# Tail of the output stage: sum of squares for the final RMS norm, and the split of the output write-back

A Trainium2 kernel in raw Bass, reviewed for correctness before it was run.

## The reference

~~~python
import jax, jax.numpy as jnp
from jax import lax
import numpy as np
D_MODEL = 2048
BATCH = 1
SEQ = 256
DEPTH = 1
DEC_BATCH = 8
DEC_SEQ = 1
PAST_LEN = 2048
PAGE_SIZE = 128
D_POOL = D_MODEL // 2
POOL_WINDOWS = (2, 4, 8, 16)
POOL_GROUPS = len(POOL_WINDOWS)
POOL_GROUP_DIM = D_POOL // POOL_GROUPS
POOL_BUF = max(POOL_WINDOWS) - 1
N_HEADS = 8
HEAD_DK = D_MODEL // 16
HEAD_DV = D_MODEL // 8
D_QK = N_HEADS * HEAD_DK
D_V = N_HEADS * HEAD_DV
CHUNK = 128
ROPE_BASE = 10000.0
EPS = 1e-6
D_IN = 2 * D_POOL + 2 * D_QK + 2 * D_V
SPLITS = (D_POOL, 2 * D_POOL, 2 * D_POOL + D_QK, 2 * D_POOL + 2 * D_QK, 2 * D_POOL + 2 * D_QK + D_V)
kernel_name = 'pool_retention_gated_hybrid_step'
def rmsnorm(x, g):
    xf = x.astype(jnp.float32)
    xf = xf * lax.rsqrt(jnp.mean(xf * xf, axis=-1, keepdims=True) + EPS)
    return xf * g.astype(jnp.float32)
def rotary(x, start):
    T = x.shape[1]
    half = HEAD_DK // 2
    inv = ROPE_BASE ** (-jnp.arange(half, dtype=jnp.float32) / half)
    pos = start + jnp.arange(T, dtype=jnp.float32)
    ang = pos[:, None] * inv[None, :]
    cos = jnp.cos(ang)[None, :, None, :]
    sin = jnp.sin(ang)[None, :, None, :]
    x1, x2 = x[..., :half], x[..., half:]
    return jnp.concatenate([x1 * cos - x2 * sin, x1 * sin + x2 * cos], axis=-1)
def pool_mixer(xa, buf, start, pool_w, pool_scale):
    B, T, _ = xa.shape
    P = POOL_BUF
    ext = jnp.concatenate([buf.astype(jnp.float32), xa.astype(jnp.float32)], axis=1)
    cs = jnp.concatenate([jnp.zeros((B, 1, D_POOL), jnp.float32), jnp.cumsum(ext, axis=1)], axis=1)
    pos = start + jnp.arange(T)
    outs = []
    for g, w in enumerate(POOL_WINDOWS):
        sl = slice(g * POOL_GROUP_DIM, (g + 1) * POOL_GROUP_DIM)
        win = cs[:, P + 1:P + 1 + T, sl] - cs[:, P + 1 - w:P + 1 - w + T, sl]
        cnt = jnp.minimum(pos + 1, w).astype(jnp.float32)[None, :, None]
        outs.append(win / cnt - ext[:, P:, sl])
    pooled = jnp.stack(outs, axis=2)
    mixed = jnp.einsum('btgc,gcd->btgd', pooled, pool_w).reshape(B, T, D_POOL) * pool_scale
    return mixed, ext[:, -POOL_BUF:]
def retention(q, k, v, S0):
    B, H, T, _ = q.shape
    C = min(CHUNK, T)
    NC = T // C
    lg = jnp.log1p(-jnp.power(2.0, -5.0 - jnp.arange(N_HEADS, dtype=jnp.float32)))
    idx = jnp.arange(C, dtype=jnp.float32)
    diff = idx[:, None] - idx[None, :]
    dmask = jnp.where(diff[None] >= 0, jnp.exp(jnp.maximum(diff, 0.0)[None] * lg[:, None, None]), 0.0)
    q_dec = jnp.exp((idx + 1.0)[None, :] * lg[:, None])[..., None]
    k_dec = jnp.exp((C - 1.0 - idx)[None, :] * lg[:, None])[..., None]
    chunk_dec = jnp.exp(C * lg)[:, None, None]
    def to_chunks(a):
        return jnp.moveaxis(a.reshape(B, H, NC, C, a.shape[-1]), 2, 0)
    def step(S, inp):
        qc, kc, vc = inp
        scores = jnp.einsum('bhld,bhmd->bhlm', qc, kc) * dmask
        o = jnp.einsum('bhlm,bhmv->bhlv', scores, vc) + jnp.einsum('bhld,bhdv->bhlv', qc * q_dec, S)
        S = chunk_dec * S + jnp.einsum('bhld,bhlv->bhdv', kc * k_dec, vc)
        return S, o
    S, o = lax.scan(step, S0, (to_chunks(q), to_chunks(k), to_chunks(v)))
    o = jnp.moveaxis(o, 0, 2).reshape(B, H, T, HEAD_DV)
    return o, S
def mixer_layer(x, c, buf, S0, start, ada_w, ada_b, g_pre, g_post, w_in, pool_w, pool_scale,
                gn_g, w_a_proj, w_b_proj, w_merge, b_merge, w_out):
    B, T, _ = x.shape
    mod = jax.nn.silu(c.astype(jnp.float32)) @ ada_w + ada_b
    shift, scale, gate = jnp.split(mod, 3, axis=-1)
    h = rmsnorm(x, g_pre) * (1.0 + scale[:, None]) + shift[:, None]
    z = h @ w_in
    a_x, a_g, q, k, v, b_g = jnp.split(z, SPLITS, axis=-1)
    y_a, new_buf = pool_mixer(a_x, buf, start, pool_w, pool_scale)
    y_a = y_a * jax.nn.silu(a_g)
    q = rotary(q.reshape(B, T, N_HEADS, HEAD_DK), start)
    k = rotary(k.reshape(B, T, N_HEADS, HEAD_DK), start) * (HEAD_DK ** -0.5)
    v = v.reshape(B, T, N_HEADS, HEAD_DV)
    o, S = retention(q.transpose(0, 2, 1, 3), k.transpose(0, 2, 1, 3), v.transpose(0, 2, 1, 3),
                     S0.astype(jnp.float32))
    o = o.transpose(0, 2, 1, 3)
    mu = jnp.mean(o, axis=-1, keepdims=True)
    var = jnp.mean(jnp.square(o - mu), axis=-1, keepdims=True)
    o = (o - mu) * lax.rsqrt(var + EPS) * gn_g
    y_b = o.reshape(B, T, D_V) * jax.nn.silu(b_g)
    ya = y_a @ w_a_proj
    yb = y_b @ w_b_proj
    gates = jax.nn.sigmoid(h @ w_merge + b_merge)
    g_a, g_b = jnp.split(gates, 2, axis=-1)
    out = rmsnorm((g_a * ya + g_b * yb) @ w_out, g_post)
    y = x.astype(jnp.float32) + gate[:, None] * out
    return y.astype(x.dtype), new_buf.astype(buf.dtype), S.astype(S0.dtype)
def setup_inputs(seed: int = 0) -> dict:
    key = jax.random.key(seed)
    ks = jax.random.split(key, 20)
    f32 = jnp.float32
    nrm = lambda k, shape, s: jax.random.normal(k, shape, f32) * s
    D = D_MODEL
    return {
        'x_prompt': nrm(ks[0], (BATCH, SEQ, D), 1.0),
        'x_sample': nrm(ks[1], (DEC_BATCH, DEC_SEQ, D), 1.0),
        'state_pool': nrm(ks[2], (DEPTH, DEC_BATCH, POOL_BUF, D_POOL), 1.0),
        'state_ret': nrm(ks[3], (DEPTH, DEC_BATCH, N_HEADS, HEAD_DK, HEAD_DV), 0.5),
        'c_prompt': nrm(ks[4], (BATCH, D), 1.0),
        'c_sample': nrm(ks[5], (DEC_BATCH, D), 1.0),
        'ada_w': nrm(ks[6], (DEPTH, D, 3 * D), 0.5 * D ** -0.5),
        'ada_b': nrm(ks[7], (DEPTH, 3 * D), 0.02),
        'g_pre': 1.0 + nrm(ks[8], (DEPTH, D), 0.02),
        'g_post': 1.0 + nrm(ks[9], (DEPTH, D), 0.02),
        'w_in': nrm(ks[10], (DEPTH, D, D_IN), D ** -0.5),
        'pool_w': nrm(ks[11], (DEPTH, POOL_GROUPS, POOL_GROUP_DIM, POOL_GROUP_DIM), POOL_GROUP_DIM ** -0.5),
        'pool_scale': 1.0 + nrm(ks[12], (DEPTH, D_POOL), 0.02),
        'gn_g': 1.0 + nrm(ks[13], (DEPTH, N_HEADS, HEAD_DV), 0.02),
        'w_a_proj': nrm(ks[14], (DEPTH, D_POOL, D), D_POOL ** -0.5),
        'w_b_proj': nrm(ks[15], (DEPTH, D_V, D), D_V ** -0.5),
        'w_merge': nrm(ks[16], (DEPTH, D, 2 * D), D ** -0.5),
        'b_merge': nrm(ks[17], (DEPTH, 2 * D), 0.02),
        'w_out': nrm(ks[18], (DEPTH, D, D), D ** -0.5),
    }
def reference(x_prompt, x_sample, state_pool, state_ret, c_prompt, c_sample, ada_w, ada_b, g_pre, g_post,
              w_in, pool_w, pool_scale, gn_g, w_a_proj, w_b_proj, w_merge, b_merge, w_out):
    xp, xs = x_prompt, x_sample
    pool_p, ret_p, pool_s, ret_s = [], [], [], []
    for l in range(DEPTH):
        params = (ada_w[l], ada_b[l], g_pre[l], g_post[l], w_in[l], pool_w[l], pool_scale[l], gn_g[l],
                  w_a_proj[l], w_b_proj[l], w_merge[l], b_merge[l], w_out[l])
        buf0 = jnp.zeros((xp.shape[0], POOL_BUF, D_POOL), state_pool.dtype)
        S00 = jnp.zeros((xp.shape[0], N_HEADS, HEAD_DK, HEAD_DV), state_ret.dtype)
        xp, bp, sp = mixer_layer(xp, c_prompt, buf0, S00, 0, *params)
        xs, bs, ss = mixer_layer(xs, c_sample, state_pool[l], state_ret[l], PAST_LEN, *params)
        pool_p.append(bp)
        ret_p.append(sp)
        pool_s.append(bs)
        ret_s.append(ss)
    new_pool_prompt = jnp.stack(pool_p, axis=0)
    new_ret_prompt = jnp.stack(ret_p, axis=0)
    new_pool_sample = jnp.stack(pool_s, axis=0)
    new_ret_sample = jnp.stack(ret_s, axis=0)
    return (xp, xs, new_pool_prompt, new_ret_prompt, new_pool_sample, new_ret_sample)
_drawn_inputs = setup_inputs
def setup_inputs(seed=0):
    import zlib
    import numpy as np
    out = dict(_drawn_inputs(seed))
    spreads = {}
    factors = {'g_post': 8.0, 'pool_scale': 8.0, 'gn_g': 8.0, 'b_merge': 8.0}
    for name, (base, spread) in spreads.items():
        noise = np.random.default_rng([zlib.crc32(name.encode()), seed]).standard_normal(out[name].shape)
        drawn = base * np.exp(spread * noise) if base else spread * noise
        out[name] = __import__('jax').numpy.asarray(drawn.astype(out[name].dtype))
    for name, factor in factors.items():
        out[name] = (out[name] * factor).astype(out[name].dtype)
    return out
~~~

## The kernel before

This version passed the check below.

Parts that the change does not touch are left out, as marked.

~~~python
import numpy as np
import concourse.bass as bass
from concourse import mybir
from contextlib import ExitStack
D_MODEL = 2048
TP = 256
TS = 8
NT = TP + TS
KT = D_MODEL // 128
NC = 1 + TS
D_POOL = D_MODEL // 2
WINDOWS = (2, 4, 8, 16)
POOL_BUF = max(WINDOWS) - 1
H = 8
DK = D_MODEL // 16
DV = D_MODEL // 8
PAST_LEN = 2048
EPS = 1e-6
UNIT = KT * 128
AW = 256
V_GPRE, V_GPOST, V_ADAB, V_BMERGE, V_PSCALE = 0, 16, 32, 80, 112
V_N = 120
HC_KD0, HC_KD1, HC_GAMMA, HC_GN = TP, TP + 1, TP + 2, TP + 3
HC_N = TP + 5
Y_DVE, Y_POOL = ((0, 4), (4, 8), (8, 10), (10, 11)), ((11, 14), (14, 16))
U3_FIRST = 4
def outs(a, c, after_ya=False):
    i = 6 * a + c
    if not isinstance(a, int):
        return i + (9 if after_ya else 1)
    return i + 1 if i < 64 else (64 + 2 * (i - 63) if i < 72 else i + 9)
def build(nc, stream, ada0, ada1, xT, cT, vec, headc, trig, ident_in, ident2_in, sel_in, cnt_in, poolw, spool,
          sret, yT, npool_p, npool_s, nret_p, nret_s):
    f32, f32r = mybir.dt.float32, mybir.dt.float32r
    ALU, ACT, AX = mybir.AluOpType, mybir.ActivationFunctionType, mybir.AxisListType
    ctx = ExitStack()
    with ctx:
        def sb(name, shape, dt=f32, stack=ctx):
            return stack.enter_context(nc.sbuf_tensor(name, shape, dt))
        def sem(name):
            return ctx.enter_context(nc.semaphore(name))
        with ExitStack() as start:
            unit3_lo = sb("unit3_lo", [128, UNIT], f32r, start)
        raw = sb("raw", [128, 3, UNIT])
        w_hi = sb("w_hi", [128, 3, UNIT], f32r)
        w_lo = sb("w_lo", [128, 2, UNIT], f32r)
        h_hi = sb("h_hi", [128, KT, NT], f32r)
        h_lo = sb("h_lo", [128, KT, NT], f32r)
        cpad = sb("cpad", [128, KT, 32])
# ... lines 50 to 53 left out
        ident2 = sb("ident2", [128, 64])
        ones = sb("ones", [128, 128])
        sel = sb("sel", [128, NC])
        eps_t = sb("eps_t", [128, 1])
# ... lines 58 to 112 left out
        gate_ring = sb("gate_ring", [128, 2, UNIT], f32, late)
        sig_a = sb("sig_a", [128, NT], f32, late)
        sig_b = sb("sig_b", [128, NT], f32, late)
        yb_out = sb("yb_out", [128, NT], f32, late)
        m_f = sb("m_f", [128, NT], f32, late)
        late.close()
        h_f = v_t
        q_raw, q_swap, q_cos = work[:, 0, 0:NT], work[:, 1, 0:NT], work[:, 2, 0:NT]
        pooled, pool_w, sil_a, ya_f = v_t, v_nat, qk_t, trig_t
        banks = [ctx.enter_context(nc.psum_tensor(f"bank{n}", [128, 512], f32)) for n in range(8)]
        P = banks[0:2]
        TR, TV, SC, O0, O1, ST = banks[2:8]
        const_in = sem("const_in")
        x_in = sem("x_in")
# ... lines 127 to 134 left out
        x_sq, x_sum, x_ms, x_std, x_rstd, xn_ready = (sem("x_sq"), sem("x_sum"), sem("x_ms"), sem("x_std"),
                                                      sem("x_rstd"), sem("xn_ready"))
        hs_mul = sem("hs_mul")
        head_in, state_in, state_out, sp_out = sem("head_in"), sem("state_in"), sem("state_out"), sem("sp_out")
        rot_mul, rotated, qpad_ready = sem("rot_mul"), sem("rotated"), sem("qpad_ready")
        vs_hi_ready, vs_lo_ready, diag_ready = sem("vs_hi_ready"), sem("vs_lo_ready"), sem("diag_ready")
        step_a, step_b, step_c0, step_c1, step_d, step_e = (sem(f"step_{x}") for x in ("a", "b", "c0", "c1", "d", "e"))
        vnat_ready, kd_ready, scm_ready = sem("vnat_ready"), sem("kd_ready"), sem("scm_ready")
        o_ready, sp_ready, s_scaled, s_new, os_ready = sem("o_ready"), sem("sp_ready"), sem("s_scaled"), sem("s_new"), sem("os_ready")
        vmean_ready, vcen_ready, osmean_ready, oscen_ready = (sem("vmean_ready"), sem("vcen_ready"), sem("osmean_ready"),
                                                              sem("oscen_ready"))
        o_samples, sq_ready, sqs_ready = sem("o_samples"), sem("sq_ready"), sem("sqs_ready")
        std_ready, rstd_ready, ynorm_ready, yf_ready, yhi_ready, ylo_ready, gn_saved = (
            sem("std_ready"), sem("rstd_ready"), sem("ynorm_ready"), sem("yf_ready"), sem("yhi_ready"), sem("ylo_ready"), sem("gn_saved"))
        spool_in, poolw_in, spool_out = sem("spool_in"), sem("poolw_in"), sem("spool_out")
        exts_old, win_ready, win_step, wins_ready = sem("exts_old"), sem("win_ready"), sem("win_step"), sem("wins_ready")
        head_cols, pooled_ready, pool_mm = sem("head_cols"), sem("pooled_ready"), sem("pool_mm")
        yaf_ready, yahi_ready, yalo_ready, npool_ready, ppool_ready, ppool_out = (
            sem("yaf_ready"), sem("yahi_ready"), sem("yalo_ready"), sem("npool_ready"), sem("ppool_ready"), sem("ppool_out"))
        gate_loaded = [sem(f"gate_loaded{s}") for s in range(2)]
        gate_used, gpart_ready, gsel_done, gbias_ready, gate_ready = (
            sem("gate_used"), sem("gpart_ready"), sem("gsel_done"), sem("gbias_ready"), sem("gate_ready"))
        merge_mul, mf_ready, mhi_ready, mlo_ready = (
            sem("merge_mul"), sem("mf_ready"), sem("mhi_ready"), sem("mlo_ready"))
        out_sq, out_acc, out_gated, out_ms, out_std, out_rstd = (
            sem("out_sq"), sem("out_acc"), sem("out_gated"), sem("out_ms"), sem("out_std"), sem("out_rstd"))
        x_again, y_scaled, y_ready, y_out = sem("x_again"), sem("y_scaled"), sem("y_ready"), sem("y_out")
        y_scaled_p, y_ready_p = sem("y_scaled_p"), sem("y_ready_p")
        EARLY_HI = [w_hi[:, 0, :], w_hi[:, 1, :], w_hi[:, 2, :], unit3_hi[:, :], unit4[:, 0, :]]
        EARLY_LO = [w_lo[:, 0, :], w_lo[:, 1, :], diag[:, :, :, :].rearrange("p b q n -> p (b q n)"), unit3_lo[:, :],
                    unit4[:, 1, :]]
        EARLY_BANK = [P[0], P[1], O1, ST, P[0]]
        x_late = raw[:, :, :].rearrange("p s n -> p (s n)")[:, 0:KT * NT].rearrange("p (k t) -> p k t", k=KT)
        block = ctx.enter_context(nc.Block())
        @block.sync
        def _(sp):
            def load(a, c):
                i = 6 * a + c
                if not isinstance(a, int) or i >= 3:
                    sp.wait_ge(lo_ready, i - 2)
                if isinstance(a, int) and i == 6:
                    sp.wait_ge(proj_done, 4)
                sp.dma_start(raw[:, c % 3, :], stream[i]).then_inc(raw_loaded[c % 3], 16)
            sp.dma_start(c_in[:, :, :], cT).then_inc(const_in, 16)
            sp.dma_start(vecs[:, :], vec).then_inc(const_in, 16)
            sp.dma_start(ident[:, :], ident_in).then_inc(const_in, 16)
            sp.dma_start(sel[:, :], sel_in).then_inc(const_in, 16)
            sp.dma_start(ident2[:, :], ident2_in).then_inc(const_in, 16)
            sp.dma_start(x_t[:, :, :], xT).then_inc(x_in, 16)
            for s in range(4):
# ... lines 185 to 224 left out
            for i in range(51, 75):
                g, r = divmod(i - 51, 4)
                if g < 4 and r == 2:
# ... lines 228 to 230 left out
                    if g == 0:
                        sp.wait_ge(step_b, H)
                    else:
                        sp.wait_ge(pool_mm, g)
                    sp.dma_start(pool_w[:, :], poolw[g]).then_inc(poolw_in, 16)
# ... lines 236 to 242 left out
                    sp.dma_start(npool_p, npp_t[:, :, :]).then_inc(ppool_out, 16)
                load(8, i - 48)
            sp.wait_ge(ylo_ready, H)
            sp.wait_ge(yalo_ready, 4)
            sp.wait_ge(state_out, 16 * H)
            sp.wait_ge(sp_out, 16 * H)
            sp.wait_ge(spool_out, 64)
            sp.wait_ge(ppool_out, 16)
            for s in range(2):
                sp.dma_start(gate_ring[:, s, :], ada1[s]).then_inc(gate_loaded[s], 16)
            with sp.Fori(0, 7) as it:
                for c in range(6):
                    load(12 + it, c + 3)
                    if c in (4, 5):
                        s = c - 4
                        sp.wait_ge(gate_used, 2 * it + s + 1)
                        sp.dma_start(gate_ring[:, s, :], ada1[2 * it + 2 + s]).then_inc(gate_loaded[s], 16)
            for c in range(6):
                load(19, c + 3)
            for i in range(123, 136):
                load(20, i - 120)
            sp.wait_ge(lo_ready, 136)
            sp.dma_start(x_late, xT).then_inc(x_again, 16)
            for q in range(len(Y_DVE)):
                if q < len(Y_POOL):
                    sp.wait_ge(y_ready_p, q + 1)
                    k0, k1 = Y_POOL[q]
                    sp.dma_start(yT[:, k0:k1, :], ya_out[:, k0:k1, :]).then_inc(y_out, 16)
                sp.wait_ge(y_ready, q + 1)
                k0, k1 = Y_DVE[q]
                sp.dma_start(yT[:, k0:k1, :], ya_out[:, k0:k1, :]).then_inc(y_out, 16)
            sp.wait_ge(y_out, 16 * (len(Y_DVE) + len(Y_POOL)))
        @block.tensor
        def _(pe):
            def ada_unit(bank, w, half):
                for k in range(8):
                    j = k % 4
                    mm = pe.matmul(bank[32 * j:32 * j + 32, 0:AW], cpad[:, 8 * half + k, :],
                                   w[:, AW * k:AW * k + AW], start=(half == 0 and k < 4),
                                   stop=(half == 1 and k >= 4), tile_position=(0, 32 * j))
                return mm
            def select(bank, kind):
                for t in range(2):
                    col = (2 * kind + t) * 16
                    mm = pe.matmul(bank[:, col:col + NC], part[:, kind, 128 * t:128 * t + 128], sel[:, :],
                                   start=True, stop=True)
                return mm
            def sum_up(out, wh, wl, hi, lo, ks, depth=KT):
                for k in ks:
                    cols = slice(128 * k, 128 * k + 128)
                    pe.matmul(out, wh[:, cols], hi[:, k, :], start=(k == 0), stop=False)
                    pe.matmul(out, wh[:, cols], lo[:, k, :], start=False, stop=False)
                    mm = pe.matmul(out, wl[:, cols], hi[:, k, :], start=False, stop=(k == depth - 1))
                return mm
            def products(c, par, hi, lo, ks, depth=KT, m=0):
                at = m * depth * 128
                return sum_up(P[par][:, 0:NT], w_hi[:, c % 3, at:UNIT], w_lo[:, c % 2, at:UNIT], hi, lo, ks, depth)
            def early_products(i, ks):
                return sum_up(EARLY_BANK[i][:, 0:NT], EARLY_HI[i], EARLY_LO[i], h_hi, h_lo, ks)
            def project(a, c, hi, lo, depth=KT, parts=1, after_ya=False, last=None):
                i = 6 * a + c
                pe.wait_ge(lo_ready, i + 1)
                first = outs(a, c, after_ya) - parts
                for m in range(parts):
                    par = (c + m) % 2 if parts == 1 else m % 2
                    if isinstance(a, int) and i == 5:
                        pe.wait_ge(taken, 2)
                    elif not isinstance(a, int) or first + m >= 2:
                        pe.wait_ge(taken, first + m - 1)
                    if last and m == 0:
                        products(c, par, hi, lo, range(last[0]), depth, m)
                        pe.wait_ge(last[1], last[2])
                        products(c, par, hi, lo, range(last[0], depth), depth, m).then_inc(proj_done, 1)
                    else:
                        products(c, par, hi, lo, range(depth), depth, m).then_inc(proj_done, 1)
            pe.wait_ge(const_in, 80)
# ... lines 319 to 334 left out
            pe.wait_ge(x_sum, KT // 2)
            pe.matmul(O0[:, 0:NT], ones[:, :], osum[:, :], start=True, stop=True).then_inc(x_ms, 1)
            ada_pair(0)
            pe.wait_ge(lo_ready, 2)
# ... lines 339 to 372 left out
            def a_step(h):
# ... lines 374 to 385 left out
                pe.matmul(SC[:, 0:256], k[:, 0:128], q[:, 0:256], start=True, stop=True)
                pe.matmul(SC[:, 256:384], k[:, 128:256], q[:, 128:256], start=True, stop=True).then_inc(step_a, 1)
            def spread_v(n, bank):
                return pe.matmul(bank[:, :], ones_r[:, :], diag[:, 2 * n:2 * n + 2, :, :].rearrange("p b q n -> p (b q n)"),
# ... lines 390 to 428 left out
            def e_step(g):
                pe.wait_ge(sqs_ready, g + 1)
                pe.matmul(O0[:, 0:NT], ones[:, :], osum[:, :], start=True, stop=True).then_inc(step_e, 1)
            def head(h, first=False):
                for c in range(6):
                    if not (first and c < 5):
# ... lines 435 to 441 left out
            pe.wait_ge(const_ready, 3)
            head(0, first=True)
            with pe.Fori(1, H) as h:
                head(h)
# ... lines 446 to 460 left out
            for u in range(8):
                project(8, 16 + u, ya_hi, ya_lo, depth=8, parts=2, last=(6, yalo_ready, 4) if u == 0 else None)
            pe.wait_ge(ylo_ready, H)
            pe.wait_ge(yaf_ready, 8)
            def merge(it, first=False):
                a = 12 + it
                for c in range(6):
                    if c % 3 < 2:
                        project(a, c, h_hi, h_lo, after_ya=True)
                    else:
                        project(a, c, yb_hi, yb_lo, after_ya=True)
                    if c in (1, 3):
                        s = (c - 1) // 2
                        pe.wait_ge(gate_loaded[s], 16 * it + 16)
                        if s == 0 and not first:
                            pe.wait_ge(gpart_ready, it)
                        ada_unit(TR, gate_ring[:, s, :], s).then_inc(gate_used, 1)
                    if c == 5:
                        pe.wait_ge(gpart_ready, it + 1)
                        if not first:
                            pe.wait_ge(gbias_ready, it)
                        select(SC, 0).then_inc(gsel_done, 1)
            merge(0, first=True)
            with pe.Fori(1, 8) as it:
                merge(it)
            pe.wait_ge(mlo_ready, KT - 1)
            for c in range(6):
                project(20, c, m_hi, m_lo, last=(KT - 1, mlo_ready, KT) if c == 0 else None)
            for c in range(6):
                project(21, c, m_hi, m_lo)
            for c in range(4):
                project(22, c, m_hi, m_lo)
            pe.wait_ge(out_acc, KT)
            pe.matmul(O0[:, 0:NT], ones[:, :], sig_b[:, :], start=True, stop=True).then_inc(out_ms, 1)
        @block.scalar
        def _(act):
            def split(a, c, after_ya=False):
                i = 6 * a + c
                act.wait_ge(raw_loaded[c % 3], 16 * (2 * a + c // 3) + 16)
                hi = w_hi[:, c % 3, :]
                if isinstance(a, int) and i < 5:
                    hi = EARLY_HI[i]
                    if i == 4:
                        act.wait_ge(ada_used, 29)
                elif not isinstance(a, int):
                    act.wait_ge(proj_done, outs(a, c - 3, after_ya))
                else:
                    act.wait_ge(proj_done, outs(0, i - 3))
                act.activation(hi, raw[:, c % 3, :], ACT.Copy).then_inc(hi_ready, 1)
            act.wait_ge(const_in, 80)
            act.wait_ge(c_zero, 1)
            act.activation(cpad[:, :, 0:NC], c_in[:, :, :], ACT.Silu).then_inc(c_ready, 1)
            act.wait_ge(const_ready, 2)
            act.activation(ones_r[:, :], ones[:, :], ACT.Copy).then_inc(const_ready, 1)
            act.wait_ge(x_in, 16)
            for n in range(KT // 2):
                if n >= 2:
                    act.wait_ge(x_sum, n - 1)
                act.activation((sq_t, bg_t)[n % 2][:, :, :], x_t[:, 2 * n:2 * n + 2, :], ACT.Square).then_inc(x_sq, 1)
            def ada_copy(p):
                for kind in range(2):
                    act.wait_ge(ada_used, 4 * p + 2 * kind + 2)
                    if not (isinstance(p, int) and p == 0):
                        act.wait_ge(sel_done, 2 * p - 1 + kind)
                    act.activation(part[:, kind, :], (TR, TV)[kind][:, 0:AW], ACT.Copy).then_inc(part_ready, 1)
# ... lines 526 to 528 left out
            act.wait_ge(x_ms, 1)
            act.activation(rstd[:, :], O0[:, 0:NT], ACT.Sqrt, bias=eps_t[:, :], scale=1.0 / D_MODEL).then_inc(x_std, 1)
            ada_copy(0)
            split_h(0)
# ... lines 533 to 544 left out
            def evac_qk(h, c):
                act.wait_ge(proj_done, 6 * h + c + 1)
                if not (isinstance(h, int) and 2 * h + c == 0):
                    act.wait_ge(rotated, 2 * h + c)
                bank = P[c % 2]
# ... lines 550 to 552 left out
            def evac_v(h, t, bank):
                act.wait_ge(proj_done, 6 * h + t + 3)
                if not (isinstance(h, int) and h == 0):
                    act.wait_ge(step_a, h)
                    act.wait_ge(vs_lo_ready, h)
# ... lines 558 to 576 left out
            def square_root(g):
                act.wait_ge(step_e, g + 1)
                act.activation(rstd[:, :], O0[:, 0:NT], ACT.Sqrt, bias=eps_t[:, :], scale=1.0 / DV).then_inc(std_ready, 1)
            def y_hi(g):
                act.wait_ge(yf_ready, 2 * g + 2)
                act.activation(yb_hi[:, bass.ds(2 * g, 2), :], o_t[:, :, :], ACT.Copy).then_inc(yhi_ready, 1)
            def evac_b(h):
                act.wait_ge(step_b, h + 1)
                if not (isinstance(h, int) and h == 0):
                    act.wait_ge(ylo_ready, h)
                    act.wait_ge(sp_out, 16 * h)
                act.activation(o_t[:, 0, 0:TP], O0[:, 0:TP], ACT.Copy).then_inc(o_ready, 1)
                act.activation(o_t[:, 1, 0:TP], O1[:, 0:TP], ACT.Copy).then_inc(o_ready, 1)
                act.activation(sp_t[:, :], ST[:, 0:DV], ACT.Copy).then_inc(sp_ready, 1)
            def head(h, first=False):
                evac_qk(h, 0)
                split(h, 5 if first else 3)
# ... lines 594 to 628 left out
            for g in range(4):
# ... lines 630 to 648 left out
                for t in range(2):
                    act.wait_ge(proj_done, 51 + 4 * g + t)
                    if g == 0:
                        act.wait_ge(s_new, 4 * H)
                        act.wait_ge(qpad_ready, H)
                    else:
                        act.wait_ge(yaf_ready, 2 * g)
                    act.activation(sil_a[:, t, :], P[t][:, 0:NT], ACT.Silu).then_inc(taken, 1)
# ... lines 657 to 671 left out
            def merge_hi(n):
                act.wait_ge(mf_ready, n + 1)
                act.activation(m_hi[:, bass.ds(n, 1), :], m_f[:, :].unsqueeze(1), ACT.Copy).then_inc(mhi_ready, 1)
            def merge(it, first=False):
                a = 12 + it
                for c in range(6):
                    j, n = c % 3, 2 * it + c // 3
                    act.wait_ge(proj_done, 81 + 6 * it + c)
                    if not (first and c < 3):
                        act.wait_ge(mf_ready, n)
                    bank = P[c % 2][:, 0:NT]
                    if j == 0:
                        act.activation(sig_a[:, :], bank, ACT.Sigmoid, bias=vecs[:, bass.ds(V_BMERGE + n, 1)]).then_inc(taken, 1)
                    elif j == 1:
                        act.activation(sig_b[:, :], bank, ACT.Sigmoid, bias=vecs[:, bass.ds(V_BMERGE + 16 + n, 1)]).then_inc(taken, 1)
                    else:
                        act.activation(yb_out[:, :], bank, ACT.Copy).then_inc(taken, 1)
                    if j == 0 and not (first and c == 0):
                        merge_hi(n - 1)
                    split(a, c + 3, after_ya=True)
                    if c == 4:
                        act.wait_ge(gate_used, 2 * it + 2)
                        act.activation(part[:, 0, :], TR[:, 0:AW], ACT.Copy).then_inc(gpart_ready, 1)
            merge(0, first=True)
            with act.Fori(1, 8) as it:
                merge(it)
            merge_hi(KT - 1)
            act.activation(eps_sqrt[:, :], eps_t[:, :], ACT.Sqrt)
            def out_tile(a, n, c):
                act.wait_ge(proj_done, 129 + n)
                act.activation(ya_out[:, bass.ds(n, 1), :], P[c % 2][:, 0:NT].unsqueeze(1), ACT.Copy).then_inc(taken, 1)
                if isinstance(a, int) and 6 * a + c + 3 >= 136:
                    return
                split(a, c + 3, after_ya=True)
            with act.Fori(0, 2) as m:
                for c in range(6):
                    out_tile(20 + m, 6 * m + c, c)
            for c in range(4):
                out_tile(22, 12 + c, c)
            act.wait_ge(out_ms, 1)
            act.activation(sig_a[:, :], O0[:, 0:NT], ACT.Sqrt, bias=eps_t[:, :], scale=1.0 / D_MODEL).then_inc(out_std, 1)
        @block.gpsimd
        def _(pool):
            def spread(h):
                v = v_parts[:, :, :].bitcast(f32).rearrange("p q b -> p b q").unsqueeze(3)
                pool.tensor_tensor(diag[:, :, :, :], ident2[:, :].unsqueeze(1).unsqueeze(1).to_broadcast([128, TS, 4, 64]),
                                   v.to_broadcast([128, TS, 4, 64]), ALU.mult).then_inc(diag_ready, 1)
            def squares(g):
                pool.wait_ge(o_ready, 2 * g + 2)
                pool.wait_ge(o_samples, g + 1)
                pool.tensor_tensor(sq_t[:, :, :], o_t[:, :, :], o_t[:, :, :], ALU.mult).then_inc(sq_ready, 1)
                pool.wait_ge(sq_ready, g + 1)
                if not (isinstance(g, int) and g == 0):
                    pool.wait_ge(step_e, g)
                pool.tensor_tensor(osum[:, :], sq_t[:, 0, :], sq_t[:, 1, :], ALU.add).then_inc(sqs_ready, 1)
            def head(h, first=False):
                if not first:
                    squares(h - 1)
# ... lines 730 to 732 left out
            pool.wait_ge(const_in, 80)
            head(0, first=True)
            head(1)
            with pool.Fori(2, H) as h:
# ... lines 737 to 752 left out
            for g in range(1, 4):
                windows(g)
            pool.wait_ge(out_rstd, 1)
            pool.wait_ge(out_gated, 2 * KT)
            pool.wait_ge(x_again, 16)
            for q, (k0, k1) in enumerate(Y_POOL):
                y = ya_out[:, k0:k1, :]
                pool.tensor_tensor(y, y, yb_out[:, :].unsqueeze(1).to_broadcast([128, k1 - k0, NT]), ALU.mult).then_inc(y_scaled_p, 1)
                pool.wait_ge(y_scaled_p, q + 1)
                pool.tensor_tensor(y, y, x_late[:, k0:k1, :], ALU.add).then_inc(y_ready_p, 1)
        @block.vector
        def _(dve):
            def split(a, c, after_ya=False):
                i = 6 * a + c
                dve.wait_ge(hi_ready, i + 1)
# ... lines 768 to 778 left out
            dve.memset(eps_t[:, :], EPS)
            dve.memset(ones[:, :], 1.0).then_inc(const_ready, 1)
            dve.memset(ext[:, :, 0:16], 0.0)
            dve.memset(qpad[:, :, :], 0.0).then_inc(const_ready, 1)
# ... lines 783 to 799 left out
            HM = KT // 2 - 1
            def make_h(p):
# ... lines 802 to 816 left out
                for t in range(2):
                    dve.tensor_scalar(h_f[:, t, 0:TP].unsqueeze(1), x_t[:, bass.ds(2 * p + t, 1), 0:TP], mod_scale[:, t, 0:1], mod_shift[:, t, 0:1],
                                      ALU.mult, ALU.add).then_inc(hf_ready, 1)
                dve.tensor_tensor(h_f[:, :, TP:NT], x_t[:, bass.ds(2 * p, 2), TP:NT], mod_scale[:, :, 1:NC], ALU.mult).then_inc(hf_ready, 1)
                dve.wait_ge(hf_ready, 4 * p + 3)
                dve.tensor_tensor(h_f[:, :, TP:NT], h_f[:, :, TP:NT], mod_shift[:, :, 1:NC], ALU.add).then_inc(hf_ready, 1)
# ... lines 823 to 836 left out
            def rotate(h, c):
# ... lines 838 to 842 left out
                dve.scalar_tensor_tensor(out=q_cos, in0=q_raw, scalar=scale, in1=trig_t[:, 0, :],
                                         op0=ALU.mult, op1=ALU.mult).then_inc(rot_mul, 1)
                dve.scalar_tensor_tensor(out=q_swap, in0=q_swap, scalar=scale, in1=trig_t[:, 1, :],
                                         op0=ALU.mult, op1=ALU.mult).then_inc(rot_mul, 1)
                dve.wait_ge(rot_mul, 2 * n + 2)
                dve.tensor_tensor(qk_t[:, c, :], q_cos, q_swap, ALU.add).then_inc(rotated, 1)
# ... lines 849 to 863 left out
            def centre_v(h):
                dve.wait_ge(vnat_ready, 2 * h + 2)
                if not (isinstance(h, int) and h == 0):
                    dve.wait_ge(vcen_ready, 2 * h)
                dve.tensor_scalar(v_mean[:, :], v_sum[:, :], -1.0 / DV, None, ALU.mult).then_inc(vmean_ready, 1)
                dve.wait_ge(vmean_ready, h + 1)
                for c in range(2):
                    dve.tensor_scalar(v_cen[:, c, :], v_nat[:, DV * c:DV * c + DV], v_mean[:, c:c + 1], None,
                                      ALU.add).then_inc(vcen_ready, 1)
            def centre_samples(g):
                dve.wait_ge(os_ready, 2 * g + 2)
                dve.tensor_scalar(os_mean[:, :], os_sum[:, :], -1.0 / DV, None, ALU.mult).then_inc(osmean_ready, 1)
                dve.wait_ge(osmean_ready, g + 1)
                for i in range(2):
# ... lines 878 to 885 left out
            def norm(g):
# ... lines 887 to 891 left out
                for t in range(2):
                    dve.scalar_tensor_tensor(out=o_t[:, t, :], in0=o_t[:, t, :], scalar=gn_cur[:, t:t + 1], in1=rstd[:, :],
                                             op0=ALU.mult, op1=ALU.mult).then_inc(ynorm_ready, 1)
                dve.wait_ge(ynorm_ready, 2 * g + 2)
                for t in range(2):
                    dve.tensor_tensor(o_t[:, t, :], o_t[:, t, :], bg_t[:, t, :], ALU.mult).then_inc(yf_ready, 1)
            def y_lo(g):
                dve.wait_ge(yhi_ready, g + 1)
                dve.tensor_tensor(yb_lo[:, bass.ds(2 * g, 2), :], o_t[:, :, :], yb_hi[:, bass.ds(2 * g, 2), :].bitcast(f32),
                                  ALU.subtract).then_inc(ylo_ready, 1)
            def decay(h):
                dve.wait_ge(step_a, h + 1)
                dve.wait_ge(head_in, 16 * h + 16)
                if not (isinstance(h, int) and h == 0):
                    dve.wait_ge(step_b, h)
                    dve.wait_ge(step_d, h)
                dve.tensor_tensor(scm[:, 0:256], SC[:, 0:256], hc[:, 0:256], ALU.mult).then_inc(scm_ready, 1)
                dve.tensor_tensor(scm[:, 256:384], SC[:, 256:384], hc[:, 0:128], ALU.mult).then_inc(scm_ready, 1)
                for c in range(2):
                    dve.tensor_scalar(kd[:, c, :], TR[:, 128 * c:128 * c + 128], hc[:, HC_KD0 + c:HC_KD0 + c + 1], None,
                                      ALU.mult).then_inc(kd_ready, 1)
            def head(h, first=False):
                rotate(h, 0)
                if not first:
# ... lines 916 to 946 left out
            for g in range(4):
# ... lines 948 to 975 left out
                dve.scalar_tensor_tensor(out=pooled[:, :, 16:TP], in0=win[:, :, 32:16 + TP], scalar=1.0 / w,
                                         in1=ext[:, :, 32:16 + TP], op0=ALU.mult, op1=ALU.subtract).then_inc(pooled_ready, 1)
                count = cnt_t[:, g:g + 1, :].to_broadcast([128, 2, 16])
                dve.tensor_tensor(win[:, :, 16:32], win[:, :, 16:32], count, ALU.mult).then_inc(head_cols, 1)
                dve.wait_ge(head_cols, g + 1)
                dve.tensor_tensor(pooled[:, :, 0:16], win[:, :, 16:32], ext[:, :, 16:32], ALU.subtract).then_inc(pooled_ready, 1)
                dve.wait_ge(wins_ready, g + 1)
                dve.scalar_tensor_tensor(out=pooled[:, :, TP:NT], in0=win_s[:, :, :], scalar=1.0 / w, in1=exts[:, :, :, 15],
                                         op0=ALU.mult, op1=ALU.subtract).then_inc(pooled_ready, 1)
                dve.tensor_copy(nps_t[:, :, :, :], exts[:, :, :, 1:16]).then_inc(npool_ready, 1)
                split(8, 4 * g + 4)
# ... lines 987 to 991 left out
                for t, bank in enumerate((O1, TR)):
                    dve.scalar_tensor_tensor(out=ya_f[:, t, :], in0=bank[:, 0:NT], scalar=vecs[:, V_PSCALE + 2 * g + t:V_PSCALE + 2 * g + t + 1],
                                             in1=sil_a[:, t, :], op0=ALU.mult, op1=ALU.mult).then_inc(yaf_ready, 1)
            split_ya(3)
            for u in range(8):
                split(8, 18 + u)
            def merge_lo(n):
                dve.wait_ge(mhi_ready, n + 1)
                dve.tensor_tensor(m_lo[:, bass.ds(n, 1), :], m_f[:, :].unsqueeze(1), m_hi[:, bass.ds(n, 1), :].bitcast(f32),
                                  ALU.subtract).then_inc(mlo_ready, 1)
            def merge(it, first=False):
                a = 12 + it
                for c in range(6):
                    if c % 3 == 2:
                        n = 2 * it + c // 3
                        dve.wait_ge(taken, 81 + 6 * it + c)
                        if not (first and c == 2):
                            dve.wait_ge(mlo_ready, n)
                        dve.tensor_tensor(sig_a[:, :].unsqueeze(1), sig_a[:, :].unsqueeze(1), ya_out[:, bass.ds(n, 1), :], ALU.mult).then_inc(merge_mul, 1)
                        dve.tensor_tensor(sig_b[:, :], sig_b[:, :], yb_out[:, :], ALU.mult).then_inc(merge_mul, 1)
                        dve.wait_ge(merge_mul, 2 * n + 2)
                        dve.tensor_tensor(m_f[:, :], sig_a[:, :], sig_b[:, :], ALU.add).then_inc(mf_ready, 1)
                    split(a, c + 2, after_ya=True)
                    if c % 3 == 0 and not (first and c == 0):
                        merge_lo(2 * it + c // 3 - 1)
                dve.wait_ge(gsel_done, it + 1)
                tiles = bass.ds(2 * it, 2)
                got = SC[:, 0:32].rearrange("p (t n) -> p t n", t=2)[:, :, 0:NC]
                bias = vecs[:, bass.ds(2 * it + V_ADAB + 32, 2)].unsqueeze(2).to_broadcast([128, 2, NC])
                post = vecs[:, bass.ds(2 * it + V_GPOST, 2)].unsqueeze(2).to_broadcast([128, 2, NC])
                dve.tensor_tensor(mod_scale[:, :, :], got, bias, ALU.add).then_inc(gbias_ready, 1)
                dve.wait_ge(gbias_ready, it + 1)
                dve.tensor_tensor(gate_g[:, tiles, :], mod_scale[:, :, :], post, ALU.mult).then_inc(gate_ready, 1)
            merge(0, first=True)
            with dve.Fori(1, 8) as it:
                merge(it)
            merge_lo(KT - 1)
            def out_tile(a, n, c, first=False):
                dve.wait_ge(taken, 129 + n)
                tile = bass.ds(n, 1)
                o = ya_out[:, tile, :]
                if not first:
                    dve.wait_ge(out_acc, n)
                dve.tensor_tensor(sig_a[:, :].unsqueeze(1), o, o, ALU.mult).then_inc(out_sq, 1)
                dve.wait_ge(out_sq, n + 1)
                if first:
                    dve.tensor_copy(sig_b[:, :], sig_a[:, :]).then_inc(out_acc, 1)
                else:
                    dve.tensor_tensor(sig_b[:, :], sig_b[:, :], sig_a[:, :], ALU.add).then_inc(out_acc, 1)
                dve.tensor_tensor(ya_out[:, tile, 0:TP], ya_out[:, tile, 0:TP], gate_g[:, tile, 0:1].to_broadcast([128, 1, TP]),
                                  ALU.mult).then_inc(out_gated, 1)
                dve.tensor_tensor(ya_out[:, tile, TP:NT], ya_out[:, tile, TP:NT], gate_g[:, tile, 1:NC], ALU.mult).then_inc(out_gated, 1)
                if isinstance(a, int) and 6 * a + c + 2 >= 136:
                    return
                split(a, c + 2, after_ya=True)
            dve.wait_ge(gate_ready, 8)
            out_tile(20, 0, 0, first=True)
            for c in range(1, 6):
                out_tile(20, c, c)
            for c in range(6):
                out_tile(21, 6 + c, c)
            for c in range(4):
                out_tile(22, 12 + c, c)
            dve.wait_ge(out_std, 1)
            dve.reciprocal(yb_out[:, :], sig_a[:, :]).then_inc(out_rstd, 1)
            dve.wait_ge(out_rstd, 1)
            dve.wait_ge(out_gated, 2 * KT)
            dve.wait_ge(x_again, 16)
            for q, (k0, k1) in enumerate(Y_DVE):
                y = ya_out[:, k0:k1, :]
                dve.tensor_tensor(y, y, yb_out[:, :].unsqueeze(1).to_broadcast([128, k1 - k0, NT]), ALU.mult).then_inc(y_scaled, 1)
                dve.wait_ge(y_scaled, q + 1)
                dve.tensor_tensor(y, y, x_late[:, k0:k1, :], ALU.add).then_inc(y_ready, 1)
def constants():
    f = np.float32
# ... lines 1067 to 1087 left out
def kernel(x_prompt, x_sample, state_pool, state_ret, c_prompt, c_sample, ada_w, ada_b, g_pre, g_post,
# ... lines 1089 to 1091 left out
    A = lambda x: np.asarray(x)
# ... lines 1093 to 1134 left out
    for name, a in ins.items():
        arrays[name] = np.ascontiguousarray(a)
        aps[name] = nc.dram_tensor(name, a.shape, mybir.dt.from_np(a.dtype), kind="ExternalInput").ap()
    for name, shape in outputs.items():
        aps[name] = nc.dram_tensor(name, shape, mybir.dt.float32, kind="ExternalOutput").ap()
# ... lines 1140 to 1148 left out
~~~

## The change

The change shortens the chain between the last output projection and the final norm. Tiles 0 to 14 are still accumulated into `sig_b` on the Vector engine. The Scalar engine squares the last tile straight out of PSUM into `m_f`, and the TensorEngine adds the two parts in one accumulation group in `O0`. Tile 0's square goes directly into `sig_b`, which saves a copy, and the Vector engine's share of the result is cut into five pieces so that the first output DMA starts sooner.

~~~diff
--- before.py
+++ after.py
@@ -21,9 +21,9 @@
 V_GPRE, V_GPOST, V_ADAB, V_BMERGE, V_PSCALE = 0, 16, 32, 80, 112
 V_N = 120
 HC_KD0, HC_KD1, HC_GAMMA, HC_GN = TP, TP + 1, TP + 2, TP + 3
 HC_N = TP + 5
-Y_DVE, Y_POOL = ((0, 4), (4, 8), (8, 10), (10, 11)), ((11, 14), (14, 16))
+Y_DVE, Y_POOL = ((0, 2), (2, 5), (5, 8), (8, 10), (10, 11)), ((11, 14), (14, 16))
 U3_FIRST = 4
 def outs(a, c, after_ya=False):
     i = 6 * a + c
     if not isinstance(a, int):
@@ -155,10 +155,10 @@
         gate_used, gpart_ready, gsel_done, gbias_ready, gate_ready = (
             sem("gate_used"), sem("gpart_ready"), sem("gsel_done"), sem("gbias_ready"), sem("gate_ready"))
         merge_mul, mf_ready, mhi_ready, mlo_ready = (
             sem("merge_mul"), sem("mf_ready"), sem("mhi_ready"), sem("mlo_ready"))
-        out_sq, out_acc, out_gated, out_ms, out_std, out_rstd = (
-            sem("out_sq"), sem("out_acc"), sem("out_gated"), sem("out_ms"), sem("out_std"), sem("out_rstd"))
+        out_sq, out_acc, out_gated, last_sq, out_ms, out_std, out_rstd = (
+            sem("out_sq"), sem("out_acc"), sem("out_gated"), sem("last_sq"), sem("out_ms"), sem("out_std"), sem("out_rstd"))
         x_again, y_scaled, y_ready, y_out = sem("x_again"), sem("y_scaled"), sem("y_ready"), sem("y_out")
         y_scaled_p, y_ready_p = sem("y_scaled_p"), sem("y_ready_p")
         EARLY_HI = [w_hi[:, 0, :], w_hi[:, 1, :], w_hi[:, 2, :], unit3_hi[:, :], unit4[:, 0, :]]
         EARLY_LO = [w_lo[:, 0, :], w_lo[:, 1, :], diag[:, :, :, :].rearrange("p b q n -> p (b q n)"), unit3_lo[:, :],
@@ -263,11 +263,11 @@
                 load(20, i - 120)
             sp.wait_ge(lo_ready, 136)
             sp.dma_start(x_late, xT).then_inc(x_again, 16)
             for q in range(len(Y_DVE)):
-                if q < len(Y_POOL):
-                    sp.wait_ge(y_ready_p, q + 1)
-                    k0, k1 = Y_POOL[q]
+                if q in (2, 4):
+                    sp.wait_ge(y_ready_p, q // 2)
+                    k0, k1 = Y_POOL[q // 2 - 1]
                     sp.dma_start(yT[:, k0:k1, :], ya_out[:, k0:k1, :]).then_inc(y_out, 16)
                 sp.wait_ge(y_ready, q + 1)
                 k0, k1 = Y_DVE[q]
                 sp.dma_start(yT[:, k0:k1, :], ya_out[:, k0:k1, :]).then_inc(y_out, 16)
@@ -489,10 +489,12 @@
             for c in range(6):
                 project(21, c, m_hi, m_lo)
             for c in range(4):
                 project(22, c, m_hi, m_lo)
-            pe.wait_ge(out_acc, KT)
-            pe.matmul(O0[:, 0:NT], ones[:, :], sig_b[:, :], start=True, stop=True).then_inc(out_ms, 1)
+            pe.wait_ge(out_acc, KT - 1)
+            pe.matmul(O0[:, 0:NT], ones[:, :], sig_b[:, :], start=True, stop=False)
+            pe.wait_ge(last_sq, 1)
+            pe.matmul(O0[:, 0:NT], ones[:, :], m_f[:, :], start=False, stop=True).then_inc(out_ms, 1)
         @block.scalar
         def _(act):
             def split(a, c, after_ya=False):
                 i = 6 * a + c
@@ -698,8 +700,11 @@
             merge_hi(KT - 1)
             act.activation(eps_sqrt[:, :], eps_t[:, :], ACT.Sqrt)
             def out_tile(a, n, c):
                 act.wait_ge(proj_done, 129 + n)
+                if isinstance(a, int) and n == KT - 1:
+                    act.wait_ge(mlo_ready, KT)
+                    act.activation(m_f[:, :], P[c % 2][:, 0:NT], ACT.Square).then_inc(last_sq, 1)
                 act.activation(ya_out[:, bass.ds(n, 1), :], P[c % 2][:, 0:NT].unsqueeze(1), ACT.Copy).then_inc(taken, 1)
                 if isinstance(a, int) and 6 * a + c + 3 >= 136:
                     return
                 split(a, c + 3, after_ya=True)
@@ -1029,15 +1034,14 @@
             def out_tile(a, n, c, first=False):
                 dve.wait_ge(taken, 129 + n)
                 tile = bass.ds(n, 1)
                 o = ya_out[:, tile, :]
-                if not first:
+                if first:
+                    dve.tensor_tensor(sig_b[:, :].unsqueeze(1), o, o, ALU.mult).then_inc(out_acc, 1)
+                elif n < KT - 1:
                     dve.wait_ge(out_acc, n)
-                dve.tensor_tensor(sig_a[:, :].unsqueeze(1), o, o, ALU.mult).then_inc(out_sq, 1)
-                dve.wait_ge(out_sq, n + 1)
-                if first:
-                    dve.tensor_copy(sig_b[:, :], sig_a[:, :]).then_inc(out_acc, 1)
-                else:
+                    dve.tensor_tensor(sig_a[:, :].unsqueeze(1), o, o, ALU.mult).then_inc(out_sq, 1)
+                    dve.wait_ge(out_sq, n)
                     dve.tensor_tensor(sig_b[:, :], sig_b[:, :], sig_a[:, :], ALU.add).then_inc(out_acc, 1)
                 dve.tensor_tensor(ya_out[:, tile, 0:TP], ya_out[:, tile, 0:TP], gate_g[:, tile, 0:1].to_broadcast([128, 1, TP]),
                                   ALU.mult).then_inc(out_gated, 1)
                 dve.tensor_tensor(ya_out[:, tile, TP:NT], ya_out[:, tile, TP:NT], gate_g[:, tile, 1:NC], ALU.mult).then_inc(out_gated, 1)
~~~

## The check

The check is the build for the chip, then a run in the instruction-level simulator with its race detector on. The run must end, and the outputs must be finite and agree with the reference within bounds. The ways it can end:

A. it passes
B. a data race: two accesses to the same memory (SBUF, PSUM or DRAM) that nothing orders, a PSUM bank conflict among them
C. a semaphore race: a wait that different increments can meet, or an increment or clear that is not ordered with a wait and can change what the wait sees
D. deadlock or hang: instructions wait on each other for ever, whether the build finds the cycle, the simulator stops, or the run times out
E. NaN or inf turns up in an output or on the way
F. wrong values: finite, but they differ from the reference by more than the check allows
G. a read of memory that was never written or still holds another tile's data, or an access out of bounds
H. the build refuses the kernel: no space, an operand or instruction that the hardware rules do not allow, or a check of the builder such as low-precision accumulation
I. the chip stops the program with an error

## The review, before the run

**Semaphore counts**
- `out_acc`: one increment for tile 0 and one for each of tiles 1 to 14, so 15. `pe.wait_ge(out_acc, KT - 1)` wants 15. `sig_b` is not written after that.
- `out_sq`: tile 0 no longer increments it. Tile n makes it n, and `dve.wait_ge(out_sq, n)` matches.
- `dve.wait_ge(out_acc, n)` orders the rewrite of `sig_a` behind the previous add, and the read of `sig_b` behind its last write.
- `last_sq`: one increment. `out_tile(22, 15, 3)` has an int `a`, so the branch is taken exactly once. In the loop, `a` is an expression and the test short-circuits.
- `out_gated` still reaches 32, because tile 15 is still gated.

**Reuse of `m_f`.** The Scalar engine waits `mlo_ready, KT`. `merge_lo(15)`, the last Vector reader, is then done. It waited `mhi_ready`, so `merge_hi(15)` is done too. The TensorEngine reads `m_f` only after `last_sq`. Safe.

**Reuse of `sig_a` and `sig_b`.** The final Sqrt writes `sig_a` after `out_ms`. That follows `out_acc` 15, so the last add has finished reading `sig_a`. The first write of `sig_b` comes after `merge_lo(15)`, whose `mhi_ready` wait implies that the last `m_f` add is complete. Safe.

**PSUM.** The `O0` group opens with `start=True, stop=False` and closes with `start=False, stop=True`, over the same columns and on one engine. Nobody reads it until `out_ms`. The Scalar engine reads `P[1]` twice after `proj_done` 144, and no later projection reuses that bank. `O0` is another bank, so there is no collision. Both operands are fp32, as in `ada_unit`'s groups.

**Write-back.** `Y_DVE` covers 0 to 11 without gap or overlap, and `Y_POOL` covers 11 to 16. `q in (2, 4)` waits `y_ready_p` 1 and 2 and picks `Y_POOL[0]` and `Y_POOL[1]`. Seven DMAs give 112, which is the final wait. `x_late` is still loaded behind `lo_ready` 136.

**Numerics.** Tiles 0 to 14 plus tile 15 are each counted once. The square of tile 15 is taken before gating, from the same PSUM values that are copied to `ya_out`.

**Deadlock.** The new waits depend only on earlier work: `merge_lo(15)` precedes the Vector engine's output tiles, and the Square needs only `proj_done` and `mlo_ready`.

**Least trusted place: the `first` branch of the Vector engine's `out_tile`.** Before the change, every tile's square was followed by `dve.wait_ge(out_sq, n + 1)`. That wait protected the read of `sig_a`. It also made sure that the square had finished reading `o` before the in-place gating overwrote the same bytes.

Now tile 0 runs `dve.tensor_tensor(sig_b[:, :].unsqueeze(1), o, o, ALU.mult).then_inc(out_acc, 1)`. The next instruction writes `ya_out[:, tile, 0:TP]`, and the one after writes `TP:NT`. Both overwrite tile 0 of `ya_out`, which the square is reading. The first wait on `out_acc` is in tile 1, after both writes. For tiles 1 to 14 the `out_sq` wait still separates the pair, and tile 15 has no Vector square.

The streaming order of one engine probably keeps this right on silicon. The Trainium skill's VectorE page measures stale results for a read after a write with no semaphore, and does not report this opposite direction. The simulator's detector may be stricter.

The kernel elsewhere guards write-after-read on the same engine, with `dve.wait_ge(vcen_ready, 2 * h)` before `v_mean` and `dve.wait_ge(mlo_ready, n)` before `m_f`. No visible line of the passing version has two adjacent Vector instructions in this relation without a wait. `dve.wait_ge(out_acc, 1)` before the gating would close it.

Chances: A 0.44, B 0.49, C 0.01, D 0.01, E 0.01, F 0.02, G 0.01, H 0.01, I 0.00.

Forecast: B

## The result

The version failed with a data race.

~~~text
RaceCondition: Single-core race (core 0)
WRITE(ya_out) without proper synchronization with prior op READ(ya_out) which is DVE instruction #612, but this WRITE is only synchronized with DVE instructions through #611.
Prior Instruction I-5875 : DVE TensorTensor wait:S[taken]>=129 out=[dt.float32@sig_b_set:[[264, 128], [1, 264]]] in=[dt.float32@ya_out_set:[[4224, 128], [1, 264]], dt.float32@ya_out_set:[[4224, 128], [1, 264]]] op=AluOpType.mult  update:S[out_acc]++1
Current Instruction I-5876 : DVE TensorTensor out=[dt.float32@ya_out_set:[[4224, 128], [1, 256]]] in=[dt.float32@ya_out_set:[[4224, 128], [1, 256]], dt.float32@gate_g_set:[[144, 128], [9, 1], [0, 256]]] op=AluOpType.mult  update:S[out_gated]++1
~~~

## The repair

A later version passed the same check. Against the failing version:

~~~diff
--- before.py
+++ after.py
@@ -1031,18 +1031,19 @@
             with dve.Fori(1, 8) as it:
                 merge(it)
             merge_lo(KT - 1)
             def out_tile(a, n, c, first=False):
                 dve.wait_ge(taken, 129 + n)
                 tile = bass.ds(n, 1)
                 o = ya_out[:, tile, :]
                 if first:
                     dve.tensor_tensor(sig_b[:, :].unsqueeze(1), o, o, ALU.mult).then_inc(out_acc, 1)
+                    dve.wait_ge(out_acc, 1)
                 elif n < KT - 1:
                     dve.wait_ge(out_acc, n)
                     dve.tensor_tensor(sig_a[:, :].unsqueeze(1), o, o, ALU.mult).then_inc(out_sq, 1)
                     dve.wait_ge(out_sq, n)
                     dve.tensor_tensor(sig_b[:, :], sig_b[:, :], sig_a[:, :], ALU.add).then_inc(out_acc, 1)
                 dve.tensor_tensor(ya_out[:, tile, 0:TP], ya_out[:, tile, 0:TP], gate_g[:, tile, 0:1].to_broadcast([128, 1, TP]),
                                   ALU.mult).then_inc(out_gated, 1)
                 dve.tensor_tensor(ya_out[:, tile, TP:NT], ya_out[:, tile, TP:NT], gate_g[:, tile, 1:NC], ALU.mult).then_inc(out_gated, 1)
                 if isinstance(a, int) and 6 * a + c + 2 >= 136:
~~~

## Why

The fault lies in the first branch of the Vector engine's `out_tile`. For tile 0 the changed code runs `dve.tensor_tensor(sig_b[:, :].unsqueeze(1), o, o, ALU.mult).then_inc(out_acc, 1)`, where `o` is `ya_out[:, tile, :]`. The next Vector instruction gates the same tile in place: it writes `ya_out[:, tile, 0:TP]`. No wait stands between them.

The tool names this pair. The prior instruction has `wait:S[taken]>=129`, which is `129 + n` with n = 0. It reads 264 columns of `ya_out` as both inputs, writes `sig_b` and updates `S[out_acc]`. Within `out_tile`, the first branch alone multiplies straight into `sig_b`, so this is tile 0.

The current instruction writes 256 columns of `ya_out`, reads `gate_g` and updates `S[out_gated]`. It is the first gating line and prints no wait. The square is Vector instruction #612, and the write is ordered only behind instructions through #611. Program order on the Vector engine did not count as order for this detector here; a semaphore wait does.

Before the change the square went into `sig_a` and incremented `out_sq`, and `dve.wait_ge(out_sq, n + 1)` followed for every tile. The wait was needed for the read of `sig_a` that came next. It also proved that the square had finished reading `ya_out` before the gating overwrote it.

Writing tile 0's square directly into `sig_b` removed the read of `sig_a`, and the wait was dropped with it. The second job of that wait was then left undone. The next wait on `out_acc` is `dve.wait_ge(out_acc, n)` in tile 1, after both gating writes of tile 0.

The other tiles are not affected. Tiles 1 to 14 keep `dve.wait_ge(out_sq, n)` between square and gating. Tile 15 has no Vector square; the Scalar engine squares it from PSUM.

The repair is one line, `dve.wait_ge(out_acc, 1)`, directly after the square. Only that square can bring `out_acc` from 0 to 1, so the wait is met only once the square has completed. It stands before both gating writes and so covers `TP:NT` as well, a write that overlaps the same read and that the report does not name.

This is a real ordering, not a way to quiet the tool. It cannot hang, since the increment comes from an earlier instruction in the same queue. The repair has no other changed line. The passing run therefore also clears the rest of the change for this check: the two-part sum in `O0`, the reuse of `m_f` and the five-piece write-back.

The evidence does not settle whether the outputs of the failing version would have been wrong, because no comparison with the reference is shown for it.

## On a chip

Nothing shown measures this case, a write over bytes that the Vector instruction just before it is still reading. The Trainium skill's VectorE page reports stale data for the opposite direction, a read after a write with no semaphore, and describes a pipeline drain after each instruction, but adds that a next instruction that is not held starts earlier. By that page's model the gating write is not held here, since the operands of both instructions start at partition 0 of SBUF. Harm on a chip is therefore neither shown nor ruled out.

## The review in hindsight

The review forecast the right letter and named the right pair of instructions. The deciding step was to ask what the removed `dve.wait_ge(out_sq, n + 1)` had protected besides `sig_a`: "It also made sure that the square had finished reading `o` before the in-place gating overwrote the same bytes." The review then located the next `out_acc` wait in tile 1, too late for tile 0. The wait it proposed, `dve.wait_ge(out_acc, 1)` before the gating, is the repair.

The near-even split between B and A rested on the remark that "the streaming order of one engine probably keeps this right on silicon". That remark bears on the chip, not on a detector that follows semaphores. The review's own observation, that the passing kernel guards such pairs on one engine with waits such as `dve.wait_ge(mlo_ready, n)`, supported a firmer forecast.

## What to carry to other kernels

When a change deletes an intermediate buffer, list everything that the wait beside it ordered before deleting the wait too. A wait placed for a read after a write may also hold back a later in-place write over the producer's inputs. Under this race detector, treat two adjacent Vector instructions as unordered unless a semaphore wait or an explicit drain says otherwise, in the write-after-read direction as well. Special first and last branches of a loop body need their own check, since the general branch may keep a wait that they lack.
